# A change to a kernel

A Trainium2 kernel in Tile for eight cores. Each change is traced through the code before it is run; then its result is given, and at the end why.

## The inputs

From the reference program:

~~~python
D_MODEL = 1024
BATCH = 1
SEQ = 2048
DEPTH = 1
DA_HEADS = 4
DA_HEAD_DIM = 64
DA_V_DIM = 2 * DA_HEAD_DIM
DA_WIDTH = DA_HEADS * DA_V_DIM
QK_WIDTH = DA_HEADS * 2 * DA_HEAD_DIM
FT_GROUPS = 4
FT_GROUP_DIM = 128
FT_WIDTH = FT_GROUPS * FT_GROUP_DIM
MIX_WIDTH = DA_WIDTH + FT_WIDTH
IN_PROJ_WIDTH = 2 * QK_WIDTH + DA_WIDTH + FT_WIDTH
D_FF = 2816
CONV_WIDTH = 3
Q_BLOCK = 128
EPS = 1e-6
SUBLN_EPS = 1e-5
kernel_name = "hybrid_diffattn_fnet_convffn_encoder"
_drawn_inputs = setup_float32
def setup_float32(seed: int = 0) -> dict:
    key = jax.random.key(0)
    ks = jax.random.split(key, 16)
    f32 = jnp.float32
    nrm = lambda k, shape, s: (jax.random.normal(k, shape, f32) * s)
    return {
        "x": jax.random.normal(ks[0], (BATCH, SEQ, D_MODEL), f32),
        "g_mix": 1.0 + nrm(ks[1], (DEPTH, D_MODEL), 0.02),
        "w_in": nrm(ks[2], (DEPTH, D_MODEL, IN_PROJ_WIDTH), D_MODEL ** -0.5),
        "lambda_q1": nrm(ks[3], (DEPTH, DA_HEAD_DIM), 0.1),
        "lambda_k1": nrm(ks[4], (DEPTH, DA_HEAD_DIM), 0.1),
        "lambda_q2": nrm(ks[5], (DEPTH, DA_HEAD_DIM), 0.1),
        "lambda_k2": nrm(ks[6], (DEPTH, DA_HEAD_DIM), 0.1),
        "g_subln": 1.0 + nrm(ks[7], (DEPTH, DA_V_DIM), 0.02),
        "w_ft": nrm(ks[8], (DEPTH, FT_GROUPS, FT_GROUP_DIM, FT_GROUP_DIM), FT_GROUP_DIM ** -0.5),
        "w_out": nrm(ks[9], (DEPTH, MIX_WIDTH, D_MODEL), MIX_WIDTH ** -0.5),
        "g_ffn": 1.0 + nrm(ks[10], (DEPTH, D_MODEL), 0.02),
        "w_up": nrm(ks[11], (DEPTH, D_MODEL, 2 * D_FF), D_MODEL ** -0.5),
        "w_conv": nrm(ks[12], (DEPTH, CONV_WIDTH, 2 * D_FF), CONV_WIDTH ** -0.5),
        "b_conv": nrm(ks[13], (DEPTH, 2 * D_FF), 0.01),
        "w_down": nrm(ks[14], (DEPTH, D_FF, D_MODEL), D_FF ** -0.5),
        "g_final": 1.0 + nrm(ks[15], (D_MODEL,), 0.02),
    }
def setup_float32(seed=0):
    import zlib
    import numpy as np
    out = dict(_drawn_inputs(seed))
    spreads = {}
    factors = {'lambda_q1': 4.03,
     'lambda_k1': 2.924,
     'lambda_q2': 8.0,
     'g_subln': 5.391,
     'g_ffn': 4.649,
     'b_conv': 8.0,
     'g_final': 2.864}
    for name, (base, spread) in spreads.items():
        noise = np.random.default_rng([zlib.crc32(name.encode()), seed]).standard_normal(out[name].shape)
        drawn = base * np.exp(spread * noise) if base else spread * noise
        out[name] = __import__('jax').numpy.asarray(drawn.astype(out[name].dtype))
    for name, factor in factors.items():
        out[name] = (out[name] * factor).astype(out[name].dtype)
    return out
def setup_inputs():
    return {k: jnp.asarray(v).astype(jnp.bfloat16) for k, v in setup_float32(0).items()}
~~~

## The kernel

This version passes the check below.

~~~python
from contextlib import ExitStack
import numpy as np
import ml_dtypes
import concourse.bass as bass
from concourse import mybir
from concourse.replica_groups import get_cc_xor_peer_info
BF = mybir.dt.bfloat16
F32 = mybir.dt.float32
ACT = mybir.ActivationFunctionType
ALU = mybir.AluOpType
AX = mybir.AxisListType
S, D, H, DFF = 2048, 1024, 4, 2816
T = S // 8
NP = DFF // 128
CH = [(0, 6), (6, 12), (12, 18), (18, 22)]
DEPTH = 3
SAFE = 36.0
MB = 15 * 128
LAMBDA_INIT = 0.2
def input_shard_spec():
    return {}
def _classes():
    return [(list(range(1, 1025, 2)), 8), (list(range(0, 1025, 4)), 4), (list(range(2, 1025, 4)), 4)]
def _consts():
    bf = ml_dtypes.bfloat16
    c = {}
    c["ident"] = np.eye(128, dtype=np.float32).astype(bf)
    sel = np.zeros((128, 2), np.float32)
    sel[127, 0] = 1.0
    sel[0, 1] = 1.0
    c["sel"] = sel.astype(bf)
    ch = np.arange(128)[:, None].astype(np.float64)
    cs = np.zeros((128, 256))
    cs[:, 0:65] = np.cos(2 * np.pi * ch * np.arange(65)[None] / 128) / 512.0
    cs[:, 193:256] = np.sin(2 * np.pi * ch * np.arange(1, 64)[None] / 128) / 512.0
    c["cs"] = cs.astype(np.float32).astype(bf)
    parts = []
    for ks, nt in _classes():
        n = np.arange(128 * nt, dtype=np.int64)[:, None]
        ang = 2 * np.pi * ((n * np.array(ks, dtype=np.int64)[None]) % S) / S
        t = np.stack([np.cos(ang), np.sin(ang)]).reshape(2, nt, 128, len(ks))
        parts.append(t.transpose(0, 2, 1, 3).reshape(2, 128, -1))
    c["seq"] = np.ascontiguousarray(np.concatenate(parts, axis=2)).astype(np.float32).astype(bf)
    rt = np.zeros((128, 128), np.float32)
    rt[0, 0] = 1.0
    rt[64, 64] = 1.0
    for kk in range(1, 64):
        rt[kk, kk] = 1.0
        rt[128 - kk, kk] = 1.0
        rt[128 - kk, 64 + kk] = 1.0
        rt[kk, 64 + kk] = -1.0
    c["rt"] = rt.astype(bf)
    t = np.arange(S)
    lo, hi = (t % 128).astype(np.float64), (t // 128).astype(np.float64)
    kr = np.zeros((4, S))
    kr[0], kr[1], kr[2], kr[3] = 1.0, 1.0, hi, lo
    c["krows"] = kr.astype(np.float32).astype(bf)
    qr = np.zeros((4, 2, 4, S))
    tp = np.zeros((4, 128, 31 * 128))
    dist = np.abs(np.arange(31 * 128)[None, :] - MB - np.arange(128)[:, None])
    for h in range(4):
        sl = 2.0 ** (-8.0 * (h + 1) / 4) * 8.0
        for s, sg in ((0, 1.0), (1, -1.0)):
            qr[h, s, 0] = -sg * sl * 128 * hi
            qr[h, s, 1] = -sg * sl * lo
            qr[h, s, 2] = sg * sl * 128
            qr[h, s, 3] = sg * sl
        tp[h] = np.exp(-sl / 8.0 * dist)
    c["qrows"] = qr.astype(np.float32).astype(bf)
    c["toep"] = tp.astype(np.float32).astype(bf)
    pc = np.zeros((8, 128, 8), np.float32)
    for r in range(8):
        pc[r, :, 0] = 1.0 if r % 2 == 0 else 0.0
        pc[r, :, 1] = 0.0 if r % 2 == 0 else -1.0
        pc[r, :, 2] = 0.0 if r == 0 else 1.0
        pc[r, :, 3] = 0.0 if r == 7 else 1.0
        pc[r, :, 4] = 1.0 if r % 2 == 0 else -1.0
    c["pc"] = pc
    return c
class InOrder:
    def __init__(self, tc, eng):
        self.tc, self.eng = tc, eng
    def __getattr__(self, name):
        fn = getattr(self.eng, name)
        def call(*a, **k):
            return self.tc.keep_in_program_order(fn(*a, **k))
        return call
def kernel(tc, ins, outs):
    nc = tc.nc
    out = outs[0]
    RG = [list(range(8))]
    C = {k: nc.inline_tensor(v, name="cst_" + k) for k, v in _consts().items()}
    pid = nc.sync.partition_id()
    x = ins["x"]
    sy, ac, ve, gp, pe = nc.sync, nc.scalar, nc.vector, nc.gpsimd, nc.tensor
    LNEXP = "natural_log_exp_and_others"
    SYNC = mybir.DependencyInfo(mybir.DependencyClass.Sync, mybir.DependencyReason.DATA)
    NOSYNC = mybir.DependencyInfo(mybir.DependencyClass.NoSync, mybir.DependencyReason.DATA)
    chain = []
    def behind(b, a):
        tc.add_manual_dep(b.ins, a.ins.name, NOSYNC, reason="queue order")
        return b
    queue = []
    def queued(b):
        if queue:
            behind(b, queue[-1])
        queue.append(b)
        return b
    def bulk(out, in_, after=()):
        b = queued(sy.dma_start(out=out, in_=in_))
        if len(chain) >= DEPTH:
            tc.add_manual_dep(b.ins, chain[-DEPTH].ins.name, SYNC, reason="bulk load pacing")
        for a in after:
            tc.add_manual_dep(b.ins, a.ins.name, SYNC, reason="bulk load behind an exchange")
        chain.append(b)
    ac.preload_act_table_set(LNEXP)
    es0 = ExitStack()
    P0 = es0.enter_context(tc.sbuf_pool(name="pers", bufs=1, side="left"))
    ident = P0.tile([128, 128], BF, name="ident")
    sel = P0.tile([128, 2], BF, name="sel")
    ones = P0.tile([128, 512], BF, name="ones")
    pc = P0.tile([128, 8], F32, name="pc")
    xt = P0.tile([128, 2, D], BF, name="xt")
    xh = P0.tile([128, D], BF, name="xh")
    vT1 = P0.tile([128, 97], F32, name="vT1")
    vT2 = P0.tile([128, 88], F32, name="vT2")
    gsub = P0.tile([128, 1], F32, name="gsub")
    coef = P0.tile([128, 1], F32, name="coef")
    epsb = P0.tile([128, 2], F32, name="epsb")
    gfin = P0.tile([128, D], BF, name="gfin")
    wo = P0.tile([128, 8, D], BF, name="wo")
    zT = P0.tile([128, 4, 258], BF, name="zT")
    h2 = P0.tile([128, 8, 258], BF, name="h2")
    oin = [P0.tile([128, 8, 128], BF, name=f"oin{i}") for i in range(2)]
    ohal = P0.tile([128, 8, 128], BF, name="ohal")
    fin = P0.tile([128, 8, 258], BF, name="fin")
    mixT = P0.tile([128, 4, 258], BF, name="mixT")
    F4 = P0.tile([128, 4, 258], BF, name="F4")
    wft = P0.tile([128, 4, 128], BF, name="wft")
    rt = P0.tile([128, 128], BF, name="rt")
    rw = P0.tile([128, 4, 128], BF, name="rw")
    gfT = vT1[:, 0:8]
    bcv = vT1[:, 9:53]
    w0T = vT1[:, 53:97]
    w1T = vT2[:, 0:44]
    w2T = vT2[:, 44:88]
    esB = ExitStack()
    PB = esB.enter_context(tc.sbuf_pool(name="poolB", bufs=1, side="left"))
    CLS = _classes()
    seq = PB.tile([128, sum(len(ks) * nt for ks, nt in CLS)], BF, name="seq")
    fold = [PB.tile([128, nt, 128], BF, name=f"fold{i}") for i, (_, nt) in enumerate(CLS)]
    v1 = PB.tile([97, 128], BF, name="v1")
    v2 = PB.tile([88, 128], BF, name="v2")
    lamv = PB.tile([128, 4, 64], BF, name="lamv")
    lamp = PB.tile([128, 2, 64], F32, name="lamp")
    lams = PB.tile([128, 4], F32, name="lams")
    fsrc = PB.tile([128, 8, 258], BF, name="fsrc")
    osrc = [PB.tile([128, 9, 128], BF, name=f"osrc{i}") for i in range(2)]
    kq = PB.tile([128, 8, 512], BF, name="kq")
    toep = PB.tile([128, 31 * 128], BF, name="toep")
    vv = PB.tile([128, 8, 2, 130], BF, name="vv")
    ua = PB.tile([128, 8, 2, 128], BF, name="ua")
    esA = ExitStack()
    PA = esA.enter_context(tc.sbuf_pool(name="poolA", bufs=1, side="right"))
    QA = esA.enter_context(tc.psum_pool(name="psA", bufs=1))
    win = PA.tile([128, 8, 2048], BF, name="win")
    cs = PA.tile([128, 256], BF, name="cs")
    gmb = PA.tile([128, D], BF, name="gmb")
    hx = PA.tile([128, 2, D], BF, name="hx")
    junk = PA.tile([128, D], BF, name="junk")
    hT = PA.tile([128, 8, T], BF, name="hT")
    kqs = PA.tile([64, 8, 512], BF, name="kqs")
    vvs = PA.tile([128, 8, 2, 130], BF, name="vvs")
    uas = PA.tile([128, 8, 2, 128], BF, name="uas")
    uT = PA.tile([128, 4, T], BF, name="uT")
    st = PA.tile([128, 8], F32, name="st")
    sqk = PA.tile([64, 8, 512], BF, name="sqk")
    mx = PA.tile([128, 4], F32, name="mx")
    mxb = PA.tile([128, 4], BF, name="mxb")
    fl = PA.tile([1, 4], F32, name="fl")
    fli = PA.tile([1, 1], mybir.dt.int32, name="fli")
    rmx = PA.tile([128, 16], F32, name="rmx")
    kz = PA.tile([128, S], BF, name="kz")
    qp = PA.tile([128, S], BF, name="qp")
    qm = PA.tile([128, S], BF, name="qm")
    sall = PA.tile([128, S], F32, name="sall")
    sone = PA.tile([128, 512], F32, name="sone")
    xv = x[0, bass.ds(pid * T, T), :].rearrange("(t p) d -> p t d", p=128)
    w = ins["w_in"][0].rearrange("(k p) f -> p k f", p=128)
    hid = pid // 2
    for t in range(2):
        sy.dma_start(out=xt[:, t, :], in_=xv[:, t, :])
    ac.dma_start(out=gmb[:], in_=ins["g_mix"][0:1, :].broadcast_to([128, D]))
    ac.dma_start(out=ident[:], in_=C["ident"][:, :])
    for c in range(0, 2048, 256):
        sy.dma_start(out=win[:, :, c:c + 256], in_=w[:, :, c:c + 256])
    qrow = C["qrows"][bass.ds(hid, 1), :, :, :].rearrange("a s f t -> (a s) f t")
    sy.dma_start(out=cs[:], in_=C["cs"][:, :])
    sy.dma_start(out=pc[:], in_=C["pc"][bass.ds(pid, 1), :, :].rearrange("a p f -> (a p) f"))
    ve.memset(ones[:], 1.0)
    ve.memset(epsb[:, 0:1], 1e-6)
    ve.memset(epsb[:, 1:2], 1e-5)
    wm = QA.tile([128, 512], F32, name="wm", tag="mm", bufs=4)
    for i in range(14):
        pe.matmul(wm[:], lhsT=ones[:, 0:128], rhs=ones[:], start=True, stop=True)
    esX = ExitStack()
    cc = esX.enter_context(tc.collective(
        replica_groups=RG, sems=5,
        shared_outs=[kq[0:64], vv[:], ua[:], oin[0][:], oin[1][:], ohal[:], fin[:]]))
    def a2a(sem, dsts, srcs, pats):
        inc = 0
        for d_, s_, p_ in zip(dsts, srcs, pats):
            inc += cc.remote_dma_broadcast_einops(d_, s_, remote_sem=cc.sems[sem], rearrange=p_)
        cc.wait_inc(cc.sems[sem], inc, acquire=dsts)
        return cc.last_trigger
    fixed = [InOrder(tc, e) for e in (ac, ve, gp)]
    fac, fve, fgp = fixed
    sqh = PA.tile([128, 512], BF, name="sqh")
    def hx_scale(t, q):
        hs_ = hx[:, t, q * 512:q * 512 + 512]
        fve.tensor_scalar(out=hs_, in0=hs_, scalar1=st[:, 4 + t:5 + t], scalar2=None, op0=ALU.mult)
    def hx_transpose(t, q):
        pt = QA.tile([128, 4, 128], BF, name="pt", tag="pt", bufs=4)
        for k in range(4):
            pe.transpose(out=pt[:, k, :], in_=hx[:, t, (q * 4 + k) * 128:(q * 4 + k + 1) * 128], identity=ident[:])
        (fac.copy if t == 0 else fve.tensor_copy)(out=hT[:, q * 4:q * 4 + 4, t * 128:(t + 1) * 128], in_=pt[:])
    fac.activation(out=junk[:], in_=xt[:, 0, :], func=ACT.Square, accum_out=st[:, 0:1])
    fac.activation(out=st[:, 2:3], in_=st[:, 0:1], func=ACT.Ln, scale=1.0 / D, bias=epsb[:, 0:1])
    fac.activation(out=st[:, 4:5], in_=st[:, 2:3], func=ACT.Exp, scale=-0.5)
    fac.activation(out=junk[:, 512:D], in_=xt[:, 1, 512:D], func=ACT.Square, accum_out=st[:, 6:7])
    fve.tensor_tensor(out=hx[:, 0, :], in0=xt[:, 0, :], in1=gmb[:], op=ALU.mult)
    fve.scalar_tensor_tensor(out=sqh[:], in0=xt[:, 1, 0:512], scalar=1.0, in1=xt[:, 1, 0:512],
                             op0=ALU.mult, op1=ALU.mult, accum_out=st[:, 1:2])
    fve.tensor_scalar(out=st[:, 7:8], in0=st[:, 1:2], scalar1=1.0 / D, scalar2=1e-6, op0=ALU.mult, op1=ALU.add)
    fgp.tensor_tensor(out=hx[:, 1, 512:D], in0=xt[:, 1, 512:D], in1=gmb[:, 512:D], op=ALU.mult)
    fac.activation(out=st[:, 3:4], in_=st[:, 6:7], func=ACT.Ln, scale=1.0 / D, bias=st[:, 7:8])
    fac.activation(out=st[:, 5:6], in_=st[:, 3:4], func=ACT.Exp, scale=-0.5)
    hx_scale(0, 0)
    hx_scale(0, 1)
    fve.tensor_tensor(out=hx[:, 1, 0:512], in0=xt[:, 1, 0:512], in1=gmb[:, 0:512], op=ALU.mult)
    hx_transpose(0, 0)
    hx_scale(1, 0)
    hx_scale(1, 1)
    hx_transpose(0, 1)
    hx_transpose(1, 0)
    hx_transpose(1, 1)
    gp = fgp
    gp.memset(vvs[:, :, :, 128:130], 1.0)
    gp.memset(osrc[0][:, 8:9, :], 0.0)
    gp.memset(osrc[1][:, 0:1, :], 0.0)
    gp.memset(fsrc[:, 0:1, 0:1], 0.0)
    gp.memset(fsrc[:, 7:8, 257:258], 0.0)
    gp.memset(xh[:], 0.0)
    gp.memset(ohal[:], 0.0)
    for z in (kz, qp, qm):
        gp.memset(z[64:128, :], 0.0)
    gp = nc.gpsimd
    sy.dma_start(out=kz[64:68, :], in_=C["krows"][:, :])
    sy.dma_start(out=qp[64:68, :], in_=qrow[0])
    sy.dma_start(out=qm[64:68, :], in_=qrow[1])
    for ct in range(8):
        ps = QA.tile([128, 256], F32, name="psqk", tag="mm", bufs=4)
        for k in range(8):
            pe.matmul(ps[:], lhsT=win[:, k, ct * 128:(ct + 1) * 128], rhs=hT[:, k, :],
                      start=(k == 0), stop=(k == 7))
        hh, off = ct % 4, (ct // 4) * 256
        cp = ve.tensor_copy if ct % 2 == 0 else ac.copy
        cp(out=kqs[:, 2 * hh, off:off + 256], in_=ps[0:64, :])
        cp(out=kqs[:, 2 * hh + 1, off:off + 256], in_=ps[64:128, :])
    tr1 = a2a(0, [kq[0:64]], [kqs[:]], ["R p S f -> S p R f"])
    vvv = vvs[:].rearrange("p (h c) t f -> p h c t f", c=2)
    uav = uas[:].rearrange("p (h c) t f -> p h c t f", c=2)
    for t in range(2):
        ps = QA.tile([128, 512], F32, name="psv", tag="mm", bufs=4)
        for k in range(8):
            pe.matmul(ps[:], lhsT=hT[:, k, t * 128:(t + 1) * 128], rhs=win[:, k, 1024:1536],
                      start=(k == 0), stop=(k == 7))
        for c_ in range(2):
            b = (ve.tensor_copy if t == 0 else ac.copy)(
                out=vvv[:, :, c_, t, 0:128], in_=ps[:].rearrange("p (h v) -> p h v", h=4))
            if t == 1:
                behind(b, sqa)
        if t == 0:
            sqa = ac.activation(out=sqk[:, 5:8, :], in_=kq[0:64, 5:8, :], func=ACT.Square)
            sqd = behind(ve.tensor_tensor(out=sqk[:, 0:5, :], in0=kq[0:64, 0:5, :], in1=kq[0:64, 0:5, :], op=ALU.mult), b)
    trv = a2a(1, [vv[:]], [vvs[:]], ["R p S t f -> S p R t f"])
    def proj_u(g, prev=None):
        ps = QA.tile([128, 256], F32, name="psu", tag="mm", bufs=4)
        for k in range(8):
            m = pe.matmul(ps[:], lhsT=win[:, k, 1536 + g * 128:1664 + g * 128], rhs=hT[:, k, :],
                          start=(k == 0), stop=(k == 7))
            if k == 0 and prev is not None:
                behind(m, prev)
        if g % 2 == 0:
            behind(ve.tensor_copy(out=uT[:, g, :], in_=ps[:]), sqd)
        else:
            behind(ac.copy(out=uT[:, g, :], in_=ps[:]), sqa)
        return m
    def chan_dft(g):
        for t in range(2):
            pa = QA.tile([128, 256], F32, name="psa", tag="mm", bufs=4)
            pe.matmul(pa[:], lhsT=uT[:, g, t * 128:(t + 1) * 128], rhs=cs[:], start=True, stop=True)
            (ve.tensor_copy if t == 0 else ac.copy)(
                out=uav[:, g, :, t, :], in_=pa[:].rearrange("p (c f) -> p c f", c=2))
    u0 = proj_u(0)
    pn = QA.tile([128, 32], F32, name="pn", tag="pt", bufs=4)
    for r in range(8):
        for c in range(4):
            m = pe.matmul(pn[:, r * 4 + c:r * 4 + c + 1], lhsT=sqk[:, r, c * 128:(c + 1) * 128],
                          rhs=ones[0:64, 0:1], start=True, stop=True, skip_group_check=True)
            if r == 0 and c == 0:
                behind(m, u0)
    with tc.high_priority():
        ve.reduce_max(out=mx[:, 0:2], in_=pn[:].rearrange("p (r q t) -> p q r t", q=2, t=2), axis=AX.XY)
        ve.tensor_scalar(out=mxb[:, 0:2], in0=mx[:, 0:2], scalar1=1.02, scalar2=None, op0=ALU.mult)
    u1 = proj_u(1, prev=m)
    with tc.high_priority():
        pn2 = QA.tile([128, 256], F32, name="pn2", tag="pt", bufs=4)
        for c in range(2):
            m = pe.matmul(pn2[0:1, c * 128:(c + 1) * 128], lhsT=mxb[:, c:c + 1], rhs=ident[:], start=True, stop=True,
                          skip_group_check=True)
            behind(m, u1)
        ve.reduce_max(out=fl[:, 0:2], in_=pn2[0:1, :].rearrange("p (c f) -> p c f", c=2), axis=AX.X)
        ve.tensor_tensor(out=fl[:, 2:3], in0=fl[:, 0:1], in1=fl[:, 1:2], op=ALU.mult)
        ve.tensor_scalar(out=fli[:], in0=fl[:, 2:3], scalar1=float((8.0 * SAFE) ** 2), scalar2=None, op0=ALU.is_le)
    proj_u(2, prev=m)
    chan_dft(0)
    chan_dft(1)
    proj_u(3)
    chan_dft(2)
    chan_dft(3)
    tr2 = a2a(2, [ua[:]], [uas[:]], ["R p S t f -> S p R t f"])
    def later(**kw):
        b = queued(sy.dma_start(**kw))
        tc.add_manual_dep(b.ins, tr1.ins.name, SYNC, reason="load behind an exchange")
    tpv = C["toep"][bass.ds(hid, 1), :, :].rearrange("a p f -> (a p) f")
    for i in range(0, 31, 8):
        a, b = i * 128, min(i + 8, 31) * 128
        later(out=toep[:, a:b], in_=tpv[:, a:b])
    sq_ = C["seq"][bass.ds(pid % 2, 1), :, :].rearrange("a p f -> (a p) f")
    sw = seq.shape[1] // 4
    def load_seq(i, after):
        bulk(seq[:, i * sw:(i + 1) * sw], sq_[:, i * sw:(i + 1) * sw], after=after)
    load_seq(0, [tr1])
    load_seq(1, [tr1])
    for i, nm in enumerate(("lambda_q1", "lambda_k1", "lambda_q2", "lambda_k2")):
        later(out=lamv[:, i, :], in_=ins[nm][0:1, :].broadcast_to([128, 64]))
    load_seq(2, [trv])
    later(out=v1[0:8, :], in_=ins["g_ffn"][0].rearrange("(k p) -> k p", p=128))
    later(out=v1[8:9, :], in_=ins["g_subln"][0:1, :])
    later(out=v1[9:53, :], in_=ins["b_conv"][0].rearrange("(k p) -> k p", p=128))
    later(out=v1[53:97, :], in_=ins["w_conv"][0, 0].rearrange("(k p) -> k p", p=128))
    later(out=v2[0:44, :], in_=ins["w_conv"][0, 1].rearrange("(k p) -> k p", p=128))
    later(out=v2[44:88, :], in_=ins["w_conv"][0, 2].rearrange("(k p) -> k p", p=128))
    later(out=sel[:], in_=C["sel"][:, :])
    later(out=rt[:], in_=C["rt"][:, :])
    later(out=wft[:], in_=ins["w_ft"][0].rearrange("g c d -> c g d"))
    later(out=xh[127:128, :], in_=x[0, bass.ds((pid * T + S - 1) % S, 1), :])
    later(out=xh[0:1, :], in_=x[0, bass.ds((pid * T + T) % S, 1), :])
    load_seq(3, [tr2])
    wov = ins["w_out"][0].rearrange("(k p) f -> p k f", p=128)
    for i in range(4):
        bulk(wo[:, 2 * i:2 * i + 2, :], wov[:, 2 * i:2 * i + 2, :])
    bulk(gfin[:], ins["g_final"][:].unsqueeze(0).broadcast_to([128, D]))
    ve.tensor_copy(out=kq[64:128, :, 0:256], in_=kq[0:64, :, 0:256])
    ve.tensor_copy(out=kq[64:128, :, 384:512], in_=kq[0:64, :, 384:512])
    okv = nc.values_load(fli[0:1, 0:1], min_val=0, max_val=1)
    with tc.If(okv == 0):
        rv = "p (r f) -> p r f"
        ve.tensor_copy(out=kz[0:64, :].rearrange(rv, r=8), in_=kq[0:64, :, 256:512])
        ve.tensor_copy(out=qp[0:64, :].rearrange(rv, r=8), in_=kq[0:64, :, 0:256])
        ve.tensor_copy(out=qm[0:64, :].rearrange(rv, r=8), in_=kq[0:64, :, 0:256])
        pex, ptr, vsl = win[:, 0, :], win[:, 1, :], win[:, 2, :]
        with tc.For_i(0, S, 128) as i0:
            for b in range(4):
                bs = slice(b * 512, b * 512 + 512)
                pm = [QA.tile([128, 512], F32, name="pm", tag="mm", bufs=4) for _ in range(2)]
                for p_, q_ in zip(pm, (qp, qm)):
                    pe.matmul(p_[:], lhsT=q_[:, bass.ds(i0, 128)], rhs=kz[:, bs], start=True, stop=True)
                ve.tensor_copy(out=sone[:], in_=pm[0][:])
                ve.tensor_tensor(out=sall[:, bs], in0=sone[:], in1=pm[1][:], op=ALU.min)
            ve.reduce_max(out=rmx[:, 0:1], in_=sall[:], axis=AX.X)
            ve.tensor_scalar(out=rmx[:, 1:2], in0=rmx[:, 0:1], scalar1=-0.125, scalar2=None, op0=ALU.mult)
            ac.activation(out=pex, in_=sall[:], func=ACT.Exp, scale=0.125, bias=rmx[:, 1:2], accum_out=rmx[:, 2:3])
            ve.reciprocal(out=rmx[:, 3:4], in_=rmx[:, 2:3])
            os_ = QA.tile([128, 128], F32, name="os", tag="pt", bufs=4)
            for g in range(4):
                pt = QA.tile([128, 4, 128], BF, name="ptm", tag="mm", bufs=4)
                for k in range(4):
                    c0 = (g * 4 + k) * 128
                    pe.transpose(out=pt[:, k, :], in_=pex[:, c0:c0 + 128], identity=ident[:])
                ve.tensor_copy(out=ptr[:, g * 512:g * 512 + 512], in_=pt[:].rearrange("p k q -> p (k q)"))
                for k in range(4):
                    kt = g * 4 + k
                    pe.matmul(os_[:], lhsT=ptr[:, kt * 128:kt * 128 + 128], rhs=vv[:, kt // 2, kt % 2, 0:128],
                              start=(kt == 0), stop=(kt == 15))
            ve.tensor_scalar(out=vsl[:, bass.ds(i0, 128)], in0=os_[:], scalar1=rmx[:, 3:4], scalar2=None, op0=ALU.mult)
        ve.tensor_copy(out=vv[:, :, :, 0:128], in_=vsl.rearrange("p (r t f) -> p r t f", r=8, t=2))
        ve.memset(kq[:, :, 0:256], 0.0)
        ve.memset(toep[:], 0.0)
        ve.tensor_copy(out=toep[:, MB:MB + 128], in_=ident[:])
    esA.close()
    esW = ExitStack()
    PW = esW.enter_context(tc.sbuf_pool(name="pwd", bufs=1, side="right", reuse_waits="tile"))
    wd = PW.tile([128, NP, D], BF, name="wd")
    wu0 = PW.tile([128, 8, 2, 768], BF, name="wu0")
    wuv = ins["w_up"][0].rearrange("(k p) f -> p k f", p=128)
    def load_wu(tile, c, after=(), part=range(4)):
        a, b = CH[c]
        for g, kk in [((0, 0), (0, 4), (1, 0), (1, 4))[i] for i in part]:
            bulk(tile[:, kk:kk + 4, g, :], wuv[:, kk:kk + 4, g * DFF + a * 128: g * DFF + b * 128], after=after)
    load_wu(wu0, 0)
    wdv = ins["w_down"][0].rearrange("(k p) f -> p k f", p=128)
    def load_wd(lo, hi, after=()):
        for a in range(lo, hi, 2):
            bulk(wd[:, a:a + 2, :], wdv[:, a:a + 2, :], after=after)
    raw = (pe, ac, ve)
    pe, ac, ve = (InOrder(tc, e) for e in raw)
    esP = ExitStack()
    PP = esP.enter_context(tc.sbuf_pool(name="poolP", bufs=1, side="right", reuse_waits="tile"))
    QB = esP.enter_context(tc.psum_pool(name="psB", bufs=1, reuse_waits="tile"))
    rden = PP.tile([128, 2, 9], F32, name="rden")
    rdc = PP.tile([128, 2, 9], F32, name="rdc")
    def slot(name):
        return QB.tile([128, 2, 512], F32, name=name, tag="pss", bufs=3)
    def scores(i):
        hf, b, R = i // 16, (i // 8) % 2, i % 8
        ps = slot("pss")
        for u, t in ((0, 1), (1, 0)):
            rows = slice(64 * t, 64 * t + 64)
            pe.matmul(ps[:, u, :].rearrange("p (j q) -> p j q", j=4), lhsT=kq[rows, R, 256 + t * 128:384 + t * 128],
                      rhs=kq[rows, 4 * b:4 * b + 4, hf * 128:hf * 128 + 128], start=True, stop=True)
        pt = PP.tile([128, 1024], BF, name="ptl", tag="ptl", bufs=7)
        ac.activation(out=pt[:].rearrange("p (j u q) -> p u j q", j=4, u=2), in_=ps[:].rearrange("p u (j q) -> p u j q", j=4),
                      func=ACT.Exp, scale=0.125)
        return pt
    def decay(i, pt):
        hf, b, R = i // 16, (i // 8) % 2, i % 8
        m0 = (14 - 2 * R + 8 * b + hf) * 128
        ve.tensor_tensor(out=pt[:], in0=pt[:], in1=toep[:, m0:m0 + 1024], op=ALU.mult)
    def av(i, pt):
        b, R = (i // 8) % 2, i % 8
        for jj in range(4):
            for u in range(2):
                pe.matmul(acc[jj // 2][:, (jj % 2) * 132:(jj % 2) * 132 + 129],
                          lhsT=pt[:, (2 * jj + u) * 128:(2 * jj + u) * 128 + 128], rhs=vv[:, R, 1 - u, 0:129],
                          start=(R == 0 and u == 0 and jj % 2 == 0), stop=(R == 7 and u == 1), skip_group_check=True)
    def lam_block(part):
        if part == 0:
            ve.tensor_tensor(out=lamp[:], in0=lamv[:, 0::2, :], in1=lamv[:, 1::2, :], op=ALU.mult)
            ve.reduce_sum(out=lams[:, 0:2], in_=lamp[:], axis=AX.X)
        elif part == 1:
            ac.activation(out=lams[:, 2:4], in_=lams[:, 0:2], func=ACT.Exp)
        else:
            ve.scalar_tensor_tensor(out=lams[:, 0:1], in0=lams[:, 2:3], scalar=LAMBDA_INIT, in1=lams[:, 3:4],
                                    op0=ALU.add, op1=ALU.subtract)
            ve.scalar_tensor_tensor(out=coef[:], in0=lams[:, 0:1], scalar=pc[:, 1:2], in1=pc[:, 0:1],
                                    op0=ALU.mult, op1=ALU.add)
    def folds():
        a, b = ua[:].rearrange("p r t f -> p (r t) f")[:, 0:8, :], ua[:].rearrange("p r t f -> p (r t) f")[:, 8:16, :]
        tmp = PP.tile([128, 8, 128], BF, name="tmp", tag="ftmp", bufs=1)
        ve.tensor_tensor(out=fold[0][:], in0=a, in1=b, op=ALU.subtract)
        gp.tensor_tensor(out=tmp[:], in0=a, in1=b, op=ALU.add)
        gp.tensor_tensor(out=fold[1][:], in0=tmp[:, 0:4, :], in1=tmp[:, 4:8, :], op=ALU.add)
        gp.tensor_tensor(out=fold[2][:], in0=tmp[:, 0:4, :], in1=tmp[:, 4:8, :], op=ALU.subtract)
    base = [sum(len(ks) * nt for ks, nt in CLS[:ci]) for ci in range(len(CLS))]
    def dft(ci):
        ks, nt = CLS[ci]
        L, st_ = len(ks), ks[1] - ks[0]
        pf = slot("pf")[:, 0, 0:L]
        for n in range(nt):
            pe.matmul(pf, lhsT=fold[ci][:, n, :], rhs=seq[:, base[ci] + n * L:base[ci] + (n + 1) * L],
                      start=(n == 0), stop=(n == nt - 1))
        c0 = (2, 1, 3)[ci]
        lo, hi = fsrc[:, 0:4, c0:258:st_], fsrc[:, 4:8, c0:258:st_]
        if ci == 1:
            lo, hi = fsrc[:, 0:4, 1:257:4], fsrc[:, 4:8, 1:257:4]
        ve.tensor_copy(out=lo, in_=pf[:, 0:128 * nt // 2].rearrange("p (r m) -> p r m", r=4))
        if ci == 1:
            ve.tensor_scalar(out=hi, in0=pf[:, 1:257][:, ::-1].rearrange("p (r m) -> p r m", r=4), scalar1=pc[:, 4:5],
                             scalar2=None, op0=ALU.mult)
        else:
            gp.tensor_scalar(out=hi, in0=lo[:, ::-1, ::-1], scalar1=pc[:, 4:5], scalar2=None, op0=ALU.mult)
        if ci == 2:
            gp.tensor_copy(out=fsrc[:, 1:8, 0:1], in_=fsrc[:, 0:7, 256:257])
            gp.tensor_copy(out=fsrc[:, 0:7, 257:258], in_=fsrc[:, 1:8, 1:2])
    def preps():
        pr = slot("pr")
        pe.matmul(pr[:, 0, :], lhsT=rt[:], rhs=wft[:].rearrange("p g d -> p (g d)"), start=True, stop=True)
        pe.matmul(pr[:, 1, 0:97], lhsT=v1[:], rhs=ident[0:97, 0:97], start=True, stop=True, skip_group_check=True)
        pe.matmul(pr[:, 1, 97:185], lhsT=v2[:], rhs=ident[0:88, 0:88], start=True, stop=True, skip_group_check=True)
        ve.tensor_copy(out=rw[:].rearrange("p g d -> p (g d)"), in_=pr[:, 0, :])
        ve.tensor_copy(out=vT1[:], in_=pr[:, 1, 0:97])
        ve.tensor_copy(out=vT2[:], in_=pr[:, 1, 97:185])
        ve.tensor_scalar(out=gsub[:], in0=vT1[:, 8:9], scalar1=1.0 - LAMBDA_INIT, scalar2=None, op0=ALU.mult)
    def z_prep(g):
        pz = slot("pz")
        for i in range(2):
            pe.matmul(pz[:, i, 0:258], lhsT=rw[:, g + i, :], rhs=F4[:, g + i, :], start=True, stop=True)
        ve.tensor_copy(out=zT[:, g:g + 2, :], in_=pz[:, :, 0:258])
    def sub_sum(i, dve_only):
        osum = P0.tile([128, 4, 128], BF, name="osum", tag="osum", bufs=2)
        osq = P0.tile([128, 4, 128], BF, name="osq", tag="osq", bufs=1)
        ors = P0.tile([128, 12], F32, name="ors", tag="ors", bufs=2)
        ve.tensor_tensor(out=osum[:], in0=oin[i][:, 0::2, :], in1=oin[i][:, 1::2, :], op=ALU.add)
        for h in (0, 2, 1, 3):
            if h < 2 or dve_only:
                ve.scalar_tensor_tensor(out=osq[:, h, :], in0=osum[:, h, :], scalar=1.0, in1=osum[:, h, :],
                                        op0=ALU.mult, op1=ALU.mult, accum_out=ors[:, h:h + 1])
            else:
                ac.activation(out=osq[:, h, :], in_=osum[:, h, :], func=ACT.Square, accum_out=ors[:, h:h + 1])
        return osum, ors
    def sub_ln(osum, ors):
        ac.activation(out=ors[:, 4:8], in_=ors[:, 0:4], func=ACT.Ln, scale=1.0 / 128, bias=epsb[:, 1:2])
    def sub_exp(osum, ors):
        ac.activation(out=ors[:, 8:12], in_=ors[:, 4:8], func=ACT.Exp, scale=-0.5)
    def sub_scale(osum, ors, dve_only):
        for h in (0, 2, 1, 3):
            if h < 2 or dve_only:
                pin(ve.tensor_scalar(out=osum[:, h, :], in0=osum[:, h, :], scalar1=ors[:, 8 + h:9 + h], scalar2=None, op0=ALU.mult))
            else:
                pin(ac.mul(osum[:, h, :], osum[:, h, :], ors[:, 8 + h:9 + h]))
    def sub_transpose(i, osum, pt):
        for h in range(4):
            pin(pe.transpose(out=pt[:, h, :], in_=osum[:, h, :], identity=ident[:]))
        pin(ve.tensor_scalar(out=mixT[:, :, 1 + i * 128:129 + i * 128], in0=pt, scalar1=gsub[:], scalar2=None, op0=ALU.mult))
    def pin(b):
        return b
    trig = []
    def evac(qr):
        hf, j0 = qr // 2, 4 * (qr % 2)
        av_ = [acc[b][:, 0:264].rearrange("p (j f) -> p j f", f=132) for b in range(2)]
        rd = [rden[:, hf, j0 + 2 * b:j0 + 2 * b + 2] for b in range(2)]
        for b in range(2):
            ve.reciprocal(out=rd[b].unsqueeze(2), in_=av_[b][:, :, 128:129])
        if qr == 3:
            rc = rdc[:, hf, 0:2]
            ve.tensor_scalar(out=rc, in0=rd[0], scalar1=coef[:], scalar2=None, op0=ALU.mult)
            for j in range(2):
                ac.mul(osrc[hf][:, hf + j0 + j, :], av_[0][:, j, 0:128], rc[:, j:j + 1])
        for b in range(2) if qr < 3 else (1,):
            jb = hf + j0 + 2 * b
            ve.scalar_tensor_tensor(out=osrc[hf][:, jb:jb + 2, :], in0=av_[b][:, :, 0:128], scalar=coef[:],
                                    in1=rd[b].unsqueeze(2).broadcast_to([128, 2, 128]), op0=ALU.mult, op1=ALU.mult)
    def send(hf):
        hp = 0 if hf == 0 else 127
        hs = osrc[0][0:1, 1:9, :] if hf == 0 else osrc[1][127:128, 0:8, :]
        dsts, srcs = [oin[hf][:], ohal[hp:hp + 1]], [osrc[hf][:, hf:hf + 8, :], hs]
        if hf == 0:
            dsts.append(fin[:])
            srcs.append(fsrc[:])
        trig.append(a2a(3 + hf, dsts, srcs, ["R p S f -> S p R f"] * 3))
    pts = {i: scores(i) for i in range(2)}
    acc = [QB.tile([128, 512], F32, name=f"acc{b}") for b in range(2)]
    def extras(m):
        if m == 0:
            folds()
            lam_block(0)
        elif m < 3:
            lam_block(m)
        elif 4 <= m < 7:
            dft(m - 4)
        elif m == 9:
            preps()
        elif m == 11:
            gp.tensor_tensor(out=F4[:], in0=fin[:, 0::2, :], in1=fin[:, 1::2, :], op=ALU.add)
            nrm.extend(sub_sum(0, True))
        elif m == 12:
            sub_ln(*nrm)
        elif m == 13:
            sub_exp(*nrm)
            sub_scale(*nrm, True)
        elif m == 14:
            sub_transpose(0, nrm[0], QB.tile([128, 16, 128], BF, name="ptc", tag="pss", bufs=3)[:, 0:4, :])
        elif m == 15:
            z_prep(0)
            z_prep(2)
    nrm = []
    for m in range(17):
        for i in (2 * m + 2, 2 * m + 3):
            if i < 32:
                pts[i] = scores(i)
        if m == 0:
            for _ in range(4):
                pe.matmul(acc[1][:], lhsT=ones[:, 0:128], rhs=ones[:], start=True, stop=True)
        else:
            av(2 * m - 2, pts.pop(2 * m - 2))
            av(2 * m - 1, pts.pop(2 * m - 1))
        if m < 16:
            decay(2 * m, pts[2 * m])
        if m % 4 == 0 and m > 0:
            evac(m // 4 - 1)
            if m % 8 == 0:
                send(m // 8 - 1)
        if m < 16:
            decay(2 * m + 1, pts[2 * m + 1])
        extras(m)
        if m == 8:
            load_wd(0, 12, after=[trig[0]])
    load_wd(12, NP, after=[trig[1]])
    esX.close()
    esP.close()
    esB.close()
    esC = ExitStack()
    PC = esC.enter_context(tc.sbuf_pool(name="poolC", bufs=1, side="left", reuse_waits="tile"))
    wu = [wu0]
    wu1 = PC.tile([128, 8, 2, 768], BF, name="wu1")
    xT = PC.tile([128, 8, 258], BF, name="xT")
    xg = PC.tile([128, 8, 258], BF, name="xg")
    act_t = PC.tile([128, NP, 256], BF, name="act_t")
    wu2 = PC.tile([128, 8, 2, 768], BF, name="wu2")
    rsb = PC.tile([128, 258], BF, name="rsb")
    lnb = PC.tile([128, 258], F32, name="lnb")
    load_wu(wu1, 1, after=[trig[1]])
    load_wu(wu2, 2, after=[trig[1]])
    wu += [wu1, wu2]
    esQ = ExitStack()
    QC = esQ.enter_context(tc.psum_pool(name="psC", bufs=1, reuse_waits="tile"))
    sqt = P0.tile([128, 8, 258], BF, name="sqt", tag="fin")
    pos = {}
    BANKS = {0: 0, 1: 1, 2: 2, 3: 3, 4: 4, 5: 6, 6: 7}
    first = {b: QC.tile([128, 512], F32, name=f"po_b{b}", tag=f"b{b}", bufs=1) if b != 5 else
             QC.tile([128, 4, 128], BF, name="ptc", tag="b5", bufs=1) for b in range(8)}
    def bank(dt):
        pos[dt] = first[BANKS[dt]] if dt < 7 else QC.tile([128, 512], F32, name="po7", tag="b0", bufs=1)
        return pos[dt][:, 0:258]
    def out_a(dt):
        ds = slice(dt * 128, dt * 128 + 128)
        po = bank(dt)
        for g in range(4):
            pin(pe.matmul(po, lhsT=wo[:, 4 + g, ds], rhs=zT[:, g, :], start=(g == 0), stop=False, skip_group_check=True))
        for t in range(2):
            pin(pe.matmul(po[:, 1 + t * 128:129 + t * 128], lhsT=xt[:, t, ds], rhs=ident[:], start=False, stop=False, skip_group_check=True))
        pin(pe.matmul(po[:, 0::257], lhsT=xh[:, ds], rhs=sel[:], start=False, stop=False, skip_group_check=True))
    def out_b(dt):
        ds = slice(dt * 128, dt * 128 + 128)
        po = pos[dt][:, 0:258]
        for h in range(4):
            pin(pe.matmul(po, lhsT=wo[:, h, ds], rhs=mixT[:, h, :], start=False, stop=(h == 3), skip_group_check=True))
        ac.activation(out=sqt[:, dt, :], in_=po, func=ACT.Square)
        ve.tensor_copy(out=xT[:, dt, :], in_=po)
        ve.tensor_scalar(out=xg[:, dt, :], in0=xT[:, dt, :], scalar1=gfT[:, dt:dt + 1], scalar2=None, op0=ALU.mult)
    for dt in range(5):
        out_a(dt)
    osum, ors = sub_sum(1, False)
    sub_ln(osum, ors)
    sub_exp(osum, ors)
    out_a(5)
    hal = pos[5][:, 264:280].rearrange("p (a b) -> p a b", a=2)
    hs = P0.tile([128, 4, 8], F32, name="hs")
    hqb = P0.tile([128, 8], BF, name="hqb")
    for h in range(4):
        for c in range(2):
            pin(pe.matmul(hal[:, 0, 2 * h:2 * h + 2], lhsT=ohal[:, 2 * h + c, :], rhs=sel[:], start=False,
                          stop=(c == 1), skip_group_check=True))
    pin(ve.tensor_copy(out=hs[:, 0, :], in_=hal[:, 0, :]))
    pin(ve.tensor_tensor(out=hqb[:], in0=hs[:, 0, :], in1=hs[:, 0, :], op=ALU.mult))
    sub_scale(osum, ors, False)
    out_a(6)
    pin(pe.matmul(hal[:, 1, :], lhsT=ones[:, 0:128], rhs=hqb[:], start=False, stop=True, skip_group_check=True))
    pin(ac.activation(out=hs[:, 1, :], in_=hal[:, 1, :], func=ACT.Ln, scale=1.0 / 128, bias=epsb[:, 1:2]))
    pin(ac.activation(out=hs[:, 2, :], in_=hs[:, 1, :], func=ACT.Exp, scale=-0.5))
    sub_transpose(1, osum, first[5][:])
    pin(ve.scalar_tensor_tensor(out=mixT[:, :, 0::257], in0=hs[:, 0, :].rearrange("p (h s) -> p h s", h=4), scalar=gsub[:],
                                in1=hs[:, 2, :].rearrange("p (h s) -> p h s", h=4), op0=ALU.mult, op1=ALU.mult))
    pst = QC.tile([128, 258], F32, name="pst", tag="b5", bufs=1)
    for dt in range(8):
        out_b(dt)
        if dt == 2:
            out_a(7)
        if dt > 0:
            pin(pe.matmul(pst[:], lhsT=ones[:, 0:128], rhs=sqt[:, dt - 1, :], start=(dt == 1), stop=False))
    pin(pe.matmul(pst[:], lhsT=ones[:, 0:128], rhs=sqt[:, 7, :], start=False, stop=True))
    ac.activation(out=lnb[:], in_=pst[:], func=ACT.Ln, scale=1.0 / D, bias=epsb[:, 0:1])
    ac.activation(out=rsb[:], in_=lnb[:], func=ACT.Exp, scale=-0.5)
    ve.tensor_scalar(out=xg[:, :, 0:1], in0=xg[:, :, 0:1], scalar1=pc[:, 2:3], scalar2=None, op0=ALU.mult)
    ve.tensor_scalar(out=xg[:, :, 257:258], in0=xg[:, :, 257:258], scalar1=pc[:, 3:4], scalar2=None, op0=ALU.mult)
    for k in range(8):
        ve.tensor_tensor(out=h2[:, k, :], in0=xg[:, k, :], in1=rsb[:], op=ALU.mult)
    esQ.close()
    pe, ac, ve = raw
    esR = ExitStack()
    QD = esR.enter_context(tc.psum_pool(name="psD", bufs=1, reuse_waits="tile"))
    wu3 = PW.tile([128, 8, 2, 512], BF, name="wu3", tag="wu0")
    load_wu(wu3, 3)
    wu.append(wu3)
    YC = [[(0, 512), (512, 1024)], [(0, 512), (512, 768), (768, 1024)]]
    y = [[QD.tile([128, 512], F32, name=f"y{t}{c}") for c in range(2)] for t in range(2)]
    def resid(t, c):
        a, b = YC[t][c]
        for dt in range(a // 128, b // 128):
            m = pe.matmul(y[t][c][:, dt * 128 - a:dt * 128 - a + 128], lhsT=xT[:, dt, 1 + t * 128:129 + t * 128],
                          rhs=ident[:], start=(dt == a // 128), stop=False, skip_group_check=True)
        return m
    for t in range(2):
        for c in range(2):
            resid(t, c)
    def down(t, i, cs_=(0, 1)):
        for c in cs_:
            a, b = YC[t][c]
            pe.matmul(y[t][c][:, 0:b - a], lhsT=act_t[:, i, t * 128:(t + 1) * 128], rhs=wd[:, i, a:b],
                      start=False, stop=(i == NP - 1), skip_group_check=True)
    for i in range(NP):
        c = next(q for q in range(4) if CH[q][0] <= i < CH[q][1])
        t3s = []
        for g in range(2):
            pu = QD.tile([128, 258], F32, name="pu", tag="pu", bufs=4)
            cl = (i - CH[c][0]) * 128
            for k in range(8):
                pe.matmul(pu[:], lhsT=wu[c][:, k, g, cl:cl + 128], rhs=h2[:, k, :], start=(k == 0), stop=(k == 7))
            f = g * NP + i
            t1 = PC.tile([128, 256], F32, name="t1", tag="t1", bufs=3)
            t2 = PC.tile([128, 256], F32, name="t2", tag="t2", bufs=2)
            t3 = PC.tile([128, 256], BF, name="t3", tag="t3", bufs=4)
            ac.activation(out=t1[:], in_=pu[:, 1:257], func=ACT.Identity, scale=w1T[:, f:f + 1], bias=bcv[:, f:f + 1])
            ve.scalar_tensor_tensor(out=t2[:], in0=pu[:, 0:256], scalar=w0T[:, f:f + 1], in1=t1[:], op0=ALU.mult, op1=ALU.add)
            ve.scalar_tensor_tensor(out=t3[:], in0=pu[:, 2:258], scalar=w2T[:, f:f + 1], in1=t2[:], op0=ALU.mult, op1=ALU.add)
            t3s.append(t3)
        sg = PC.tile([128, 256], BF, name="sg", tag="sg", bufs=2)
        ac.activation(out=sg[:], in_=t3s[0][:], func=ACT.Silu)
        ve.tensor_tensor(out=act_t[:, i, :], in0=sg[:], in1=t3s[1][:], op=ALU.mult)
        if i > 1:
            down(0, i - 2)
    tc.keep_in_program_order(ac.preload_act_table_set(LNEXP))
    down(0, NP - 2)
    down(0, NP - 1)
    ov = out[0].rearrange("(r t p) f -> t p r f", t=2, p=128)
    gat = [(P0 if t == 0 else PC).tile([128, 7, D], BF, name=f"gat{t}", tag=("wo", "wu1")[t]) for t in range(2)]
    for g in gat:
        gp.memset(g[:], 0.0)
    with tc.collective(replica_groups=RG, shared_outs=[g[:] for g in gat], sems=5) as cc:
        NEAR = (1, 2, 3)
        FAR = (4, 5, 6, 7)
        for t in range(2):
            plan = [(NEAR, 0, D, cc.sems[0]), (FAR, 0, D, cc.sems[1])] if t == 0 else [
                (NEAR, 0, D, cc.sems[2]), (FAR, 0, D // 2, cc.sems[3]), (FAR, D // 2, D, cc.sems[4])]
            ys = PC.tile([128, 6], F32, name="ys", tag="ys", bufs=2)
            yg = PC.tile([128, D], BF, name="yg", tag="yg", bufs=2)
            yj = PC.tile([128, 512], BF, name="yj", tag="yj", bufs=2)
            yo = P0.tile([128, D], BF, name=f"yo{t}", tag=f"oin{t}")
            if t == 1:
                y[1].append(QD.tile([128, 256], F32, name="y12", tag="pu", bufs=4))
                resid(1, 2)
            n = len(YC[t])
            for c, (a, b) in enumerate(YC[t]):
                if t == 1:
                    for i in range(NP):
                        down(1, i, (c,))
                yc = y[t][c][:, 0:b - a]
                ac.activation(out=yj[:, 0:b - a], in_=yc, func=ACT.Square, accum_out=ys[:, c:c + 1])
                ve.tensor_tensor(out=yg[:, a:b], in0=yc, in1=gfin[:, a:b], op=ALU.mult)
                if c == 0:
                    ve.tensor_scalar(out=ys[:, 3:4], in0=ys[:, 0:1], scalar1=1.0 / D, scalar2=1e-6, op0=ALU.mult, op1=ALU.add)
                elif c < n - 1:
                    ve.scalar_tensor_tensor(out=ys[:, 3:4], in0=ys[:, c:c + 1], scalar=1.0 / D, in1=ys[:, 3:4],
                                            op0=ALU.mult, op1=ALU.add)
            ac.activation(out=ys[:, 4:5], in_=ys[:, n - 1:n], func=ACT.Ln, scale=1.0 / D, bias=ys[:, 3:4])
            ac.activation(out=ys[:, 5:6], in_=ys[:, 4:5], func=ACT.Exp, scale=-0.5)
            ve.tensor_scalar(out=yo[:], in0=yg[:], scalar1=ys[:, 5:6], scalar2=None, op0=ALU.mult)
            for arm in tc.SwitchCoreId([mybir.EngineType.Pool], n=128):
                rank = arm.logical % 8
                if rank == 0:
                    cc.wait_entry_barrier(synchronizes=[])
                for ranks, a, b, sem in plan:
                    if rank in ranks:
                        to = get_cc_xor_peer_info(arm.logical, rank)
                        cc.remote_dma(gat[t][:, rank - 1, a:b], yo[:, a:b], remote_sem=sem, pid=to.peer_pid,
                                      routing_id=to.peer_routing_id, dma_engine_mask=to.peer_dma_mask)
                    elif rank == 0:
                        total = sum(bin(get_cc_xor_peer_info(arm.logical + r, r).peer_dma_mask).count("1") for r in ranks)
                        cc.wait_inc(sem, total, acquire=[gat[t][:, ranks[0] - 1:ranks[-1], a:b]])
            with tc.If(pid == 0):
                sy.dma_start(out=ov[t][:, 0, :], in_=yo[:])
                for ranks, a, b, sem in plan:
                    sy.dma_start(out=ov[t][:, ranks[0]:ranks[-1] + 1, a:b], in_=gat[t][:, ranks[0] - 1:ranks[-1], a:b])
    esR.close()
    esC.close()
    esW.close()
    es0.close()
~~~

## The check

Each version is built for the chip and then run in the instruction-level simulator with its race detector on. The run must end, and the outputs must be finite and agree with the reference within bounds. A version can fail by a data race, a semaphore race, a deadlock, NaN or inf, wrong values, a read of memory that it has not written, or a refusal by the build. The simulator fills memory that was never written with NaN and refuses most reads of bytes that still belong to an earlier tile. Tile gives a tile its slot at its first write; tiles of one tag take their slots in the order in which the code first writes them, while other ready work may be reordered; a deadlock over slots is found when the kernel is built.

## Change 1, to the kernel above

~~~diff
--- before.py
+++ after.py
@@ -160,19 +160,19 @@
     toep = PB.tile([128, 31 * 128], BF, name="toep")
     vv = PB.tile([128, 8, 2, 130], BF, name="vv")
     ua = PB.tile([128, 8, 2, 128], BF, name="ua")
+    cs = PB.tile([128, 256], BF, name="cs")
+    uas = PB.tile([128, 8, 2, 128], BF, name="uas")
+    uT = PB.tile([128, 4, T], BF, name="uT")
     esA = ExitStack()
     PA = esA.enter_context(tc.sbuf_pool(name="poolA", bufs=1, side="right"))
     QA = esA.enter_context(tc.psum_pool(name="psA", bufs=1))
     win = PA.tile([128, 8, 2048], BF, name="win")
-    cs = PA.tile([128, 256], BF, name="cs")
     gmb = PA.tile([128, D], BF, name="gmb")
     hx = PA.tile([128, 2, D], BF, name="hx")
     junk = PA.tile([128, D], BF, name="junk")
     hT = PA.tile([128, 8, T], BF, name="hT")
     kqs = PA.tile([64, 8, 512], BF, name="kqs")
     vvs = PA.tile([128, 8, 2, 130], BF, name="vvs")
-    uas = PA.tile([128, 8, 2, 128], BF, name="uas")
-    uT = PA.tile([128, 4, T], BF, name="uT")
     st = PA.tile([128, 8], F32, name="st")
     sqk = PA.tile([64, 8, 512], BF, name="sqk")
     mx = PA.tile([128, 4], F32, name="mx")
@@ -327,9 +327,6 @@
     chan_dft(0)
     chan_dft(1)
     proj_u(3)
-    chan_dft(2)
-    chan_dft(3)
-    tr2 = a2a(2, [ua[:]], [uas[:]], ["R p S t f -> S p R t f"])
     def later(**kw):
         b = queued(sy.dma_start(**kw))
         tc.add_manual_dep(b.ins, tr1.ins.name, SYNC, reason="load behind an exchange")
@@ -357,11 +354,7 @@
     later(out=wft[:], in_=ins["w_ft"][0].rearrange("g c d -> c g d"))
     later(out=xh[127:128, :], in_=x[0, bass.ds((pid * T + S - 1) % S, 1), :])
     later(out=xh[0:1, :], in_=x[0, bass.ds((pid * T + T) % S, 1), :])
-    load_seq(3, [tr2])
-    wov = ins["w_out"][0].rearrange("(k p) f -> p k f", p=128)
-    for i in range(4):
-        bulk(wo[:, 2 * i:2 * i + 2, :], wov[:, 2 * i:2 * i + 2, :])
-    bulk(gfin[:], ins["g_final"][:].unsqueeze(0).broadcast_to([128, D]))
+    load_seq(3, [trv])
     ve.tensor_copy(out=kq[64:128, :, 0:256], in_=kq[0:64, :, 0:256])
     ve.tensor_copy(out=kq[64:128, :, 384:512], in_=kq[0:64, :, 384:512])
     okv = nc.values_load(fli[0:1, 0:1], min_val=0, max_val=1)
@@ -409,7 +402,6 @@
         a, b = CH[c]
         for g, kk in [((0, 0), (0, 4), (1, 0), (1, 4))[i] for i in part]:
             bulk(tile[:, kk:kk + 4, g, :], wuv[:, kk:kk + 4, g * DFF + a * 128: g * DFF + b * 128], after=after)
-    load_wu(wu0, 0)
     wdv = ins["w_down"][0].rearrange("(k p) f -> p k f", p=128)
     def load_wd(lo, hi, after=()):
         for a in range(lo, hi, 2):
@@ -551,14 +543,27 @@
             srcs.append(fsrc[:])
         trig.append(a2a(3 + hf, dsts, srcs, ["R p S f -> S p R f"] * 3))
     pts = {i: scores(i) for i in range(2)}
+    pcd = slot("pcd")
+    for g in range(2):
+        for t in range(2):
+            pe.matmul(pcd[:, g, t * 256:t * 256 + 256], lhsT=uT[:, 2 + g, t * 128:(t + 1) * 128], rhs=cs[:],
+                      start=True, stop=True, skip_group_check=True)
+        for t in range(2):
+            ve.tensor_copy(out=uav[:, 2 + g, :, t, :], in_=pcd[:, g, t * 256:t * 256 + 256].rearrange("p (c f) -> p c f", c=2))
+    tr2 = a2a(2, [ua[:]], [uas[:]], ["R p S t f -> S p R t f"])
+    wov = ins["w_out"][0].rearrange("(k p) f -> p k f", p=128)
+    for i in range(4):
+        bulk(wo[:, 2 * i:2 * i + 2, :], wov[:, 2 * i:2 * i + 2, :])
+    bulk(gfin[:], ins["g_final"][:].unsqueeze(0).broadcast_to([128, D]))
+    load_wu(wu0, 0)
     acc = [QB.tile([128, 512], F32, name=f"acc{b}") for b in range(2)]
     def extras(m):
-        if m == 0:
+        if m == 2:
             folds()
             lam_block(0)
-        elif m < 3:
-            lam_block(m)
-        elif 4 <= m < 7:
+        elif m in (3, 4):
+            lam_block(m - 2)
+        if 4 <= m < 7:
             dft(m - 4)
         elif m == 9:
             preps()
~~~

### Trace

1. The diff, hunk by hunk.
   - `cs` (512 B), `uas` (4096 B) and `uT` (2048 B) move from right pool `PA` to left pool `PB`.
   - `chan_dft(2)`, `chan_dft(3)` and `a2a(2, ...)` leave the projection phase.
   - `load_seq(3, [tr2])` becomes `load_seq(3, [trv])`, and the `wo` and `gfin` loads leave.
   - `load_wu(wu0, 0)` leaves its place.
   - After `pts = {...}`, a new PSUM tile `pcd` (tag `pss`) takes four matmuls and four copies into `uav[:, 2 + g]`. Then come `a2a(2)`, `wo`, `gfin` and `load_wu(wu0, 0)`.
   - `extras`: `folds()` and `lam_block(0)` go from m=0 to m=2, `lam_block(1)` and `lam_block(2)` from m=1, 2 to m=3, 4. The `dft` test becomes its own `if`.

2. Space. `PB` grows by 512+4096+2048 = 6656 B. While `PA` is open the sum does not change. In the attention phase:
   - `P0` is about 52.9 KB.
   - `PB` is 51064+6656 = 57720 B.
   - `PW` is 45056+24576 = 69632 B.
   - `PP` is 144+7·2048+2048 = 16528 B.

   The total is near 196.8 KB, against about 208 KiB usable in the Trainium skill's page on SBUF. About 16 KB is spare. `PC` opens after `esB.close()`, so its own sum is unchanged.

3. Names. Do `cs`, `uT`, `uas` and `uav` still mean the same at the new block? `cs` is loaded by `sy.dma_start(out=cs[:], ...)`, and no later line before the block rebinds it (`down` uses `cs_`). `uT[:, 2]` and `uT[:, 3]` are written by `proj_u(2)` and `proj_u(3)`, both kept. `uav` is a view of `uas`, which now lives until `esB.close()`, so `esA.close()` no longer takes it away. All writers precede the reads.

4. The new matmuls. `pcd` is [128, 2, 512] F32, two banks, and g selects the bank.
   - g=0, t=0 writes columns 0:256 of bank 0, and t=1 writes 256:512.
   - g=1 does the same in bank 1.

   Does the second `start=True` spoil the first result? The Trainium skill's PSUM page says `first_mm` clears bits, not data, and neither product accumulates further. Each output is 256 columns and K is 128. The copy takes [128, 2, 256]-style data as `"p (c f) -> p c f"`, giving [128, 2, 128], the shape of `uav[:, 2+g, :, t, :]`. VectorE may read PSUM and write SBUF. Values equal those of the removed `chan_dft`.

5. PSUM slots. Tag `pss` has `bufs=3` at two banks each, plus two banks of `acc`: 8 in all.
   - `scores(0)` takes slot 0, `scores(1)` slot 1, `pcd` slot 2.
   - At m=0 `scores(2)` and `scores(3)` may reuse slots 0 and 1 after the exps of pairs 0 and 1.
   - At m=1 `scores(4)` takes the next freed slot, which may be slot 2 after the four copies.

   Can the copies be held behind something that needs `scores(4)`? On the ordered `ve` queue they precede `decay(0)`, and they need only the `pcd` matmuls. No cycle forms.

6. The exchange. `a2a(2)` reads all of `uas`: groups 0 and 1 from `chan_dft`, groups 2 and 3 from the new copies, and every one is traced earlier. Its wait acquires `ua`, which `folds()` reads at m=2. `folds()` still precedes `dft(0)` at m=4, `dft(1)` at m=5 and `dft(2)` at m=6. `fsrc` is complete before `send(0)` at m=8. Semaphore index 2 keeps its single use, and 3 and 4 follow later.

7. The loads. `load_seq(3, [trv])` only loosens an ordering hint; the data dependency on `seq` remains for `dft`. `wo` is first read by `out_a`, `gfin` in the last phase, and `wu0` by the up projection. All are loaded earlier in the trace. `wu0` over old `PA` memory stays behind the release of the tiles there. `bulk` pacing looks back three entries in `chain`, all already issued.

8. Later reuse of `uas`. `wu2` in `PC` may land over the moved tiles. Its load is held by `trig[1]`, and the sends of index 4 are traced well behind index 2, so `uas` has likely had its exchange finished. No open read is shown.

9. The lambda chain, traced through the loop. The body order is: scores, `av`, `decay(2*m)`, then `if m % 4 == 0 and m > 0: evac(m // 4 - 1)`, then `decay(2*m+1)`, then `extras(m)`.
   - m=2: `extras` runs `lam_block(0)`, writing `lamp` and `lams[:, 0:2]`.
   - m=3: `lam_block(1)` writes `lams[:, 2:4]`.
   - m=4: `evac(0)` comes first, and only then `extras(4)` runs `lam_block(2)`.

10. Who writes `coef`? The only writer is `ve.scalar_tensor_tensor(out=coef[:], ...)` in `lam_block(2)`. `evac(0)` has qr=0, hf=0, j0=0. It takes the reciprocals, skips the `qr == 3` branch, then for b=0 and 1 issues `ve.scalar_tensor_tensor(out=osrc[hf][:, jb:jb + 2, :], ..., scalar=coef[:], ...)`. That read is traced at m=4 before the write at m=4. No memset or DMA touches `coef` elsewhere.

11. Could the scheduler put the write ahead? `ve` is the `InOrder` wrapper here, so both instructions keep program order on VectorE. The dependency recorded is a write after a read, which also puts the write later. Before the diff, `lam_block(2)` ran at m=2, two trips ahead of `evac(0)`. With the diff, it runs after the first use. `evac(1)` at m=8 would be served, but `evac(0)` is not, on any schedule.

12. Weighing. Space, slots, exchange and names close. The certain fault is the scalar read of `coef` in `evac(0)` before its only write; that tile has no earlier contents of its own. NaN in `osrc[0]` would be only a consequence, met after the read itself. The forecast is failure by a read of never-written memory.

Verdict before the run: it reads memory that it has not written, or goes out of bounds (chance of passing: 3 in 100).

### Result

The version read memory that it had not written, or went out of bounds.

~~~text
concourse.bass_interp.WorkerFailure: Worker process crashed during simulation: 1 (exit code 1), 4 (exit code 1), 5 (exit code 1), 8 (exit code 1)
Worker 1 raised RuntimeError: Attempt to read data for sbuf tensor coef_109 (id: 15) accessed memory that's uninitialized
(The other workers' errors are in this exception's `raised`, and on stderr.)
~~~

## Trying a fix

Steps 9 to 11 found this fault: `coef` in the message is the tile that `evac(0)` reads before `lam_block(2)` writes it. The repair restores the lambda parts to m=0, 1 and 2, since they need nothing from `tr2`; only `folds()` has to stay delayed.

~~~diff
--- before.py
+++ after.py
@@ -561,7 +561,6 @@
         if m == 2:
             folds()
-            lam_block(0)
-        elif m in (3, 4):
-            lam_block(m - 2)
+        if m < 3:
+            lam_block(m)
         if 4 <= m < 7:
             dft(m - 4)
~~~

`lam_block(2)` now writes `coef` at m=2, ahead of `evac(0)` at m=4. Its inputs `lamv` and `pc` are loaded earlier, and the three parts keep their order. `folds()` stays at m=2, before `dft(0)`. No tile or semaphore count changes. The remaining risk is a fault in the moved exchange that the early stop hid; it traces clean, so passing is likely. Chance of passing: 88 in 100.

The patched version passed the check.

The pass confirms that `coef` is now written before its first use, and the simulator met no second fault; the patched version was not run on a chip. It cures the fault and gives up only the delay of the lambda parts. The text of the try says "only `folds()` has to stay delayed", but nothing requires that: traced at m=0, after `a2a(2, ...)`, it would also wait for `ua`. No run tested the moved loads or pools alone.

## Why change 1 failed

A tile's first write must stand before its first read in program order, because Tile orders accesses as they are traced and cannot supply a value written later. The rule comes from the stated check, the order from the code. `lam_block(2)` at m=2 protected the reader before the change. A chip would be harmed too: it would scale `osrc[0]` with whatever bytes lie in the tile, and `send(0)` ships those blocks to other cores.

The trace in hindsight. The forecast before the first run was right, and steps 9 to 11 decided it. Two steps are false in their words. Step 4 says that the copy takes "[128, 2, 256]-style data": the slice `pcd[:, g, t * 256:t * 256 + 256]` is [128, 256], and the rearrangement splits it into [128, 2, 128], so the step's conclusion holds. Step 7 says "`load_seq(3, [trv])` only loosens an ordering hint": the edge is a `SYNC` dependency, a real wait, now on `trv` instead of `tr2`. The patched version keeps the new `pcd` block, the moved loads and `folds()` at m=2, so its pass settles the doubts of steps 4 to 8 for the simulator only. Step 8 leaned on a general order of exchanges.

To carry over. When a helper that writes a tile is moved to a later trip of a software pipeline, find the first reader of that tile and compare positions inside the same trip, since a call at the end of a trip comes after a reader in its middle.
